# A change to a kernel

A Trainium2 kernel in Tile. Each change is traced through the code before it is run; then its result is given, and at the end why.

## The inputs

From the reference program:

~~~python
D_MODEL = 1024
BATCH = 1
SEQ = 1024
DEPTH = 1
DEC_BATCH = 8
DEC_SEQ = 4
PAST_LEN = 8192
PAGE_SIZE = 128
MLSTM_WIDTH = D_MODEL // 2
MLSTM_HEADS = 4
MLSTM_DH = MLSTM_WIDTH // MLSTM_HEADS
MLSTM_CHUNK = 64
SGU_WIDTH = D_MODEL // 4
SGU_HEADS = 4
SGU_DH = SGU_WIDTH // SGU_HEADS
SGU_CHUNK = 128
POOL_WIDTH = D_MODEL - MLSTM_WIDTH - SGU_WIDTH
POOL_WINDOWS = (2, 4, 8, 16)
POOL_GROUPS = len(POOL_WINDOWS)
POOL_DG = POOL_WIDTH // POOL_GROUPS
POOL_BUF = max(POOL_WINDOWS) - 1
PEER_HEADS = 8
PEER_NKEYS = 128
PEER_EXPERTS = PEER_NKEYS ** 2
PEER_TOPK = 16
PEER_DQ = 256
PEER_DK = PEER_DQ // 2
PEER_BLOCK = 128
ALPHA = (2 * DEPTH) ** 0.25
BETA = (8 * DEPTH) ** -0.25
LN_EPS = 1e-5
IN_COLS = 4 * MLSTM_WIDTH + 2 * MLSTM_HEADS + 2 * SGU_WIDTH + POOL_WIDTH
IN_SPLITS = [int(s) for s in np.cumsum([MLSTM_WIDTH] * 4 + [2 * MLSTM_HEADS] + [SGU_WIDTH] * 2 + [POOL_WIDTH])[:-1]]
kernel_name = 'hymba_mlstm_sgu_pool_peer_deepnorm_step'
~~~

The reference program's inputs, by name, type and shape:

~~~text
x_prompt: float32 [1, 1024, 1024]
x_sample: float32 [8, 4, 1024]
state_mlstm_C: float32 [1, 8, 4, 128, 128]
state_mlstm_n: float32 [1, 8, 4, 128]
state_mlstm_m: float32 [1, 8, 4]
state_pool: float32 [1, 8, 15, 256]
c_prompt: float32 [1, 1024]
c_sample: float32 [8, 1024]
w_ada: float32 [1, 1024, 6144]
b_ada: float32 [1, 6144]
w_in: float32 [1, 1024, 2824]
b_gate: float32 [1, 8]
mh_g: float32 [1, 512]
sgu_g: float32 [1, 256]
sgu_b: float32 [1, 256]
w_s: float32 [1, 4, 128, 128]
b_s: float32 [1, 4, 128]
w_pool: float32 [1, 4, 64, 64]
pool_scale: float32 [1, 256]
w_o: float32 [1, 1024, 1024]
ln1_g: float32 [1, 1024]
ln1_b: float32 [1, 1024]
w_pq: float32 [1, 1024, 2048]
peer_keys: float32 [1, 8, 2, 128, 128]
peer_u: float32 [1, 16384, 1024]
peer_v: float32 [1, 16384, 1024]
ln2_g: float32 [1, 1024]
ln2_b: float32 [1, 1024]
~~~

## The kernel

This version passes the check below. Parts that the changes do not touch are left out, as marked.

~~~python
from contextlib import ExitStack
import concourse.bass as bass
import concourse.tile as tile
from concourse import mybir
from concourse._compat import with_exitstack
F32 = mybir.dt.float32
F16 = mybir.dt.float16
BF16 = mybir.dt.bfloat16
I32 = mybir.dt.int32
U32 = mybir.dt.uint32
U16 = mybir.dt.uint16
AF = mybir.ActivationFunctionType
ALU = mybir.AluOpType
AX = mybir.AxisListType
P = 128
D = 1024
KD = D // P
NT = 8
NS = 32
NB = 8
H = 4
DH = 128
EPS = 1e-5
# ... lines 24 to 50 stand in the diff
NCAND = sum(n for _, n in CANDS)
def _cand_blocks():
# ... lines 53 to 63 left out
def kernel_body(ctx: ExitStack, tc: tile.TileContext, A, O):
    nc = tc.nc
    mm, tr = nc.tensor.matmul, nc.tensor.transpose
    V, S = nc.vector, nc.scalar
    small = ctx.enter_context(tc.tile_pool(name="small", bufs=1))
    dram = ctx.enter_context(tc.tile_pool(name="dram", bufs=1, space=bass.MemoryType.DRAM))
    psum = ctx.enter_context(tc.tile_pool(name="psum", bufs=1, space=bass.MemoryType.PSUM))
    class Scope:
        def __init__(self, name, side=None):
            self.cm = tc.tile_pool(name=name, bufs=1, side=side)
            self.pool = self.cm.__enter__()
        def close(self):
            self.cm.__exit__(None, None, None)
        def tile(self, name, shape, dtype=F32, bufs=1, tag=None):
            return self.pool.tile(list(shape), dtype, name=name, tag=tag or name, bufs=bufs)
    cur = {"front": Scope("front"), "proj": Scope("proj"), "rows": Scope("rows", "right")}
    def fin(name, n=D):
        if "fin" in cur:
            return cur["fin"].tile(name, (P, n), F32, BUFS[n], f"fin{n}")
        return xslab(name, (P, n)) if n == D else stream(name, (P, n))
    def run(*parts):
        busy = [0.0, 0.0, 0.0]
        parts = [[0.0, i, g, None] for i, g in enumerate(parts)]
        now = 0.0
        late = False
        while parts:
            if "late" in ready and not late:
# ... lines 91 to 97 stand in the diff
            now = p[0]
            ahead = AHEAD.get(p[2].__name__, 0)
            tc.cur_priority -= ahead
            c = next(p[2], "end")
            tc.cur_priority += ahead
            if c == "end":
                parts.remove(p)
            elif c[0] == "wait":
                p[3] = c[1]
            else:
                end = now
                for e in range(3):
                    if c[e]:
                        busy[e] = max(busy[e], now) + c[e]
                        end = max(end, busy[e])
                p[0] += (end - now) * next(w for k, w in reversed(PHASES) if k is None or k in ready).get(p[2].__name__, 1.0)
    def xslab(name, shape=(P, D), dtype=F32):
        return cur["front"].tile(name, shape, dtype, BUFS["x"], "x")
    def slab(name, shape=(P, D), dtype=F32):
        return cur["front"].tile(name, shape, dtype, BUFS["s"], "s")
    def stream(name, shape=(P, D)):
        return cur["front"].tile(name, shape, F32, BUFS["ws"], "ws")
    def half(name, shape=(P, 528), dtype=F32):
        return cur["front"].tile(name, shape, dtype, BUFS["h"], "h")
    W = {}
    def bank(name, shape=(P, 512)):
        return psum.tile(list(shape), F32, name=name, tag="f", bufs=5)
    def keep(name, shape, dtype=F32, bufs=1):
        return small.tile(list(shape), dtype, name=name, tag=name, bufs=bufs)
    def work(name, shape, dtype=F32, bufs=1):
        return cur["front"].tile(name, shape, dtype, bufs)
    def load(name, src, dtype=F32, alloc=None):
        t = (alloc or work)(name, src.shape, dtype)
        nc.sync.dma_start(t, src)
        return t
    ada_d = dram.tile([9, 6 * D], F32, name="ada_d")
# ... lines 134 to 139 stand in the diff
    SH2, G1, SC2, G2 = 2048, 3072, 4096, 5120
    cT = half("cT", (P, KD, 32))
    nc.sync.dma_start(cT, A["cT"])
    ident = load("ident", A["ident"], alloc=keep)
    ce = half("ce", (P, KD, 32))
    S.activation(ce, cT, AF.Exp, scale=-1.0)
    V.tensor_scalar(ce, ce, 1.0, None, op0=ALU.add)
# ... lines 147 to 150 left out
    held = {}
    def g_ada(bi):
        cols = [c0 + e for c0 in ((0, 1024), (3072, 2048), (4096, 5120))[bi] for e in (0, 512)]
        ps = bank("ps_ada")
        ab = held[bi] = stream("adab", (P, 512))
# ... lines 156 to 202 left out
                u = cur["proj"].tile("w", (P, kk, w), F32, BUFS["w"])
# ... lines 204 to 206 left out
            u = cur["proj"].tile("w", (P, 2, kk, w), F16, BUFS["w"])
# ... lines 208 to 219 left out
        ps = ((0, 0),) if len(w) == 1 else ((0, 0), (0, 1), (1, 0))
# ... lines 221 to 226 left out
    C = {}
    def load_consts():
        W["g"] = load("w_g", A["w_g"])
        for nm in ("bgT", "cmask", "cmask_s", "id4", "mhgT", "mneg_s", "keep_s", "bmask_s"):
# ... lines 231 to 236 left out
    def load_mix_consts():
        mt = cur["proj"].tile
        C["band"] = load("band", A["band0"], alloc=mt)
        for nm in ("bandp", "band_s", "bandb_s", "psT", "wpool", "wsT", "wsT_s"):
            C[nm] = load(nm, A[nm], alloc=mt)
        for nm in ("sgu_g", "sgu_b"):
            C[nm] = mt(nm, [P, 256])
            nc.sync.dma_start(C[nm], A[nm].to_broadcast([P, 256]))
        for nm, n in (("wsT", P), ("wsT_s", NS)):
            nc.gpsimd.affine_select(out=C[nm], in_=C[nm], pattern=[[0, 4], [1, n]], compare_op=ALU.is_ge, fill=0.0,
                                    base=0, channel_multiplier=-1)
        for nm, n in (("bs", P), ("bs_s", NS)):
            b = C[nm] = mt(nm, [P, 2, n])
            for e in range(2):
                for c in range(2):
                    nc.sync.dma_start(b[64 * e:64 * e + 64, c, :], A[nm][2 * c + e:2 * c + e + 1, :].to_broadcast([64, n]))
# ... lines 253 to 257 left out
    ready = set()
    X_ = {}
    def modulated(t):
        n = NS if t == NT else P
        X = xslab("X", (P, KD, n))
        if t < NT:
            nc.sync.dma_start(X, A["xT"][t])
            for k in range(KD):
                S.activation(X[:, k, :], X[:, k, :], AF.Identity, scale=adaT[:, k % 4, 2 + k // 4, 0:1],
                             bias=adaT[:, k % 4, k // 4, 0:1])
        else:
            nc.sync.dma_start(X, A["xT_s"])
            for k in range(KD):
                x3 = X[:, k, :].rearrange("p (b i) -> p b i", b=NB)
                for a, op in ((1, ALU.mult), (0, ALU.add)):
                    V.tensor_tensor(out=x3, in0=x3,
                                    in1=adaT[:, k % 4, 2 * a + k // 4, 1:9].unsqueeze(2).to_broadcast([P, NB, 4]), op=op)
        pg = bank("pg", (P, 8))
        for k in range(KD):
# ... lines 277 to 284 stand in the diff
    def rstd_of(mv, n, g, eps=EPS):
        v = mv[:n, :, 1]
# ... lines 287 to 289 left out
        V.tensor_scalar(ve, v, eps, None, op0=ALU.add)
        V.tensor_scalar(y.bitcast(I32), ve.bitcast(I32), 1, None, op0=ALU.arith_shift_right)
        V.tensor_scalar(y.bitcast(I32), y.bitcast(I32), -1.0, float(0x5F3759DF), op0=ALU.mult, op1=ALU.add)
        for i in range(3):
            V.tensor_mul(y2, y, y)
            V.tensor_mul(y2, y2, ve)
            V.tensor_scalar(y2, y2, -0.5, 1.5, op0=ALU.mult, op1=ALU.add)
            V.tensor_mul(v if i == 2 else y, y, y2)
    def heads(a):
# ... lines 299 to 305 stand in the diff
        if j < 2:
            for h in range(H):
                product(bh[:, h, :n], t, w, slice(h * P, h * P + P))
            S.activation(dh[:, :, :n], bh[:, :, :n], AF.Copy, scale=f * DH ** -0.5 if j == 0 else f)
        else:
            product(b[:n], t, w)
# ... lines 312 to 318 stand in the diff
                d3 = d[:n, 0:512]
                S.activation(d3, b[:n], AF.Exp, scale=-f)
                S.activation(d3, d3, AF.Ln, bias=1.0)
                S.activation(d3, d3, AF.Exp, scale=-1.0)
        if t == 0:
            held[j, "qkvo"] = d
        elif j < 2:
# ... lines 326 to 345 stand in the diff
            for j, d in enumerate((qT, kT)):
                nc.sync.dma_start(heads(d[:, 0:512])[:, :, :n], heads(qkvo_d[t, :, j, :])[:, :, :n])
            V.memset(VT[:n, :, 128:129], 1.0)
            nc.sync.dma_start(VT[:n, :, 0:128], heads(qkvo_d[t, :n, 2, :]))
        qT, kT = (heads(d[:, 0:512]) for d in (qT, kT))
# ... lines 351 to 355 left out
        R = work("rows", [4, 6, P], bufs=1)
# ... lines 357 to 361 left out
        S.activation(t0, t0, AF.Exp, scale=-1.0)
        S.activation(t0, t0, AF.Ln, bias=1.0)
        V.scalar_tensor_tensor(out=lf, in0=lf, scalar=0.0, in1=t0, op0=ALU.min, op1=ALU.subtract)
        yield 1.8, 0.3, 0.5 * MB
        kb = C["keep_s"] if smp else C["ones"]
        V.tensor_tensor_scan(out=rb, data0=kb[:, :n], data1=lf, initial=0.0, op0=ALU.mult, op1=ALU.add)
# ... lines 368 to 387 left out
        V.tensor_tensor(out=seg(RT[:, 2, :n]), in0=mpb, in1=seg(rm), op=ALU.subtract)
        S.activation(RT[:, 2, :n], RT[:, 2, :n], AF.Exp)
        V.tensor_tensor(out=seg(RT[:, 1, :n]), in0=seg(RT[:, 0, :n]), in1=mend.to_broadcast([4, nb, L]), op=ALU.subtract)
        S.activation(RT[:, 1, :n], RT[:, 1, :n], AF.Exp)
        dec = work("dec", [4, nb] if smp else [4, 1], bufs=1) if not smp else work("dec_s", [4, nb])
        V.tensor_tensor(out=dec.unsqueeze(2), in0=mp.unsqueeze(2), in1=mend, op=ALU.subtract)
        S.activation(dec, dec, AF.Exp)
        mn = work("m_s" if smp else "m", [4, nb], bufs=2)
        V.tensor_tensor(out=mn.unsqueeze(2), in0=seg(rb)[:, :, L - 1:L], in1=mend, op=ALU.add)
        m_prev[t + 1] = mn
        dg = work("dg_s" if smp else "dg", [4, 4, nb], bufs=1)
        V.tensor_tensor(out=dg, in0=dec.unsqueeze(1).to_broadcast([4, 4, nb]),
                        in1=C["id4"].unsqueeze(2).to_broadcast([4, 4, nb]), op=ALU.mult)
# ... lines 401 to 409 left out
        TT = work("TT", [P, 4, 4], bufs=2)
# ... lines 411 to 426 left out
        pK = bank("pK", (P, H, P))
# ... lines 428 to 435 stand in the diff
            pi = bank("pi", (P, 2, 129))
            for j in range(2):
                mm(pi[:n, j, :], lhsT=WP[:n, 2 * hh + j, :n], rhs=VT[:n, 2 * hh + j, 0:129], start=True, stop=True)
# ... lines 439 to 442 left out
        else:
# ... lines 444 to 457 left out
            for hh in range(2):
# ... lines 459 to 462 left out
                for j in range(2):
                    h = 2 * hh + j
                    V.scalar_tensor_tensor(out=Cst[:, h, 0:129], in0=Cst[:, h, 0:129], scalar=dc[:, h:h + 1],
                                           in1=pc[:, j, :], op0=ALU.mult, op1=ALU.add)
# ... lines 467 to 483 stand in the diff
        for h in range(H):
# ... lines 485 to 501 stand in the diff
        if t == 0:
# ... lines 503 to 505 left out
        return half("YA", (P, 4, P)) if h == 0 else heads(cur["proj"].tile("out", (P, 512), F32, 2))
    def y_done(t, h, Y):
        n = NS if t == NT else P
        if t > 0:
            nc.sync.dma_start(ycat_d[t, :, 4 * h:4 * h + 4, :n], Y[:, :, :n])
        ready.add(("y", t, h))
# ... lines 512 to 524 stand in the diff
        mv = keep("mv", [P, 4, 2], bufs=2)
        for g in range(4):
            V.bn_stats(st[:n, g, :], pv4[:, g, :])
        for g in range(4):
# ... lines 529 to 536 stand in the diff
        if smp:
# ... lines 538 to 570 left out
        Y = y_tile(t, 1)
        pb = bank("pb", (P, 2, P))
        ws = C["wsT_s"] if smp else C["wsT"]
# ... lines 574 to 579 left out
        py = bank("py", (P, 2, P))
# ... lines 581 to 584 left out
        V.tensor_tensor(out=Y[:, 2:4, :n], in0=py[:, :, :n], in1=C["psT"].unsqueeze(2).to_broadcast([P, 2, n]), op=ALU.mult)
# ... lines 586 to 592 left out
        mm(pd, lhsT=C["ones"], rhs=dg.rearrange("p h b -> p (h b)"), start=True, stop=True)
# ... lines 594 to 619 left out
        V.tensor_tensor(out=nq.rearrange("p h (b i) -> p h b i", b=NB),
                        in0=qT[:, :, :n].rearrange("p h (b i) -> p h b i", b=NB),
                        in1=nT.unsqueeze(3).to_broadcast([P, H, NB, 4]), op=ALU.mult)
# ... lines 623 to 638 left out
    def bc_row(name, col, t, alloc=slab, n=D):
        s = alloc(name)
        if t < NT:
            nc.sync.dma_start(s[:, 0:n], ada_d[0:1, col:col + n].to_broadcast([P, n]))
        else:
            for i in range(4):
                nc.sync.dma_start(s[i:NS:4, 0:n], ada_d[1:9, col:col + n])
        return s
# ... lines 647 to 652 left out
    rank = keep("rank16", [P, 3, 16, 16], F16)
    for e in range(3):
# ... lines 655 to 668 stand in the diff
        for t in ts:
            for h in range(2):
                yield from wait(("y", t, h))
# ... lines 672 to 674 left out
        for e in range(2):
            for t in ts:
                py[t, e] = bank("py")
            for k in range(0, KD, 2):
                w = stream("wo", (P, 2, 512))
                nc.sync.dma_start(w, A["w_o"][k * P:(k + 2) * P, e * 512:e * 512 + 512].rearrange("(k p) c -> p k c", p=P))
                for t in ts:
                    for j in range(2):
                        mm(py[t, e][:ns[t]], lhsT=Y_[t][:, k + j, :ns[t]], rhs=w[:, j, :], start=(k + j == 0),
                           stop=(k + j == KD - 1))
                yield 1.72 * len(ts), 0, 0.5 * MB
# ... lines 686 to 692 stand in the diff
            n = ns[t]
            x = slab("x")
# ... lines 695 to 699 left out
            if t < NT:
                x2T = X2[t] = slab("x2T", (P, KD, P))
                for e in range(2):
                    pt = bank("pt", (P, 4, P))
                    for j in range(4):
                        k = 4 * e + j
                        tr(pt[:, j, :], z[t][:, k * P:(k + 1) * P], ident)
                        S.activation(x2T[:, k, :], pt[:, j, :], AF.Identity, scale=GB[:, 0, k:k + 1], bias=GB[:, 1, k:k + 1])
# ... lines 708 to 719 stand in the diff
                    pt = bank("pt", (P, 4, P))
# ... lines 721 to 725 left out
    def g_route(ts, early=False):
# ... lines 727 to 770 left out
    def g_choice(ts, early=False):
# ... lines 772 to 802 left out
        V.tensor_tensor(out=DI[:, :, 1:16], in0=TF[:, :, 1:16], in1=TF[:, :, 0:15], op=ALU.subtract)
# ... lines 804 to 817 left out
        V.tensor_tensor(out=G, in0=PV, in1=PV[:, :, 0:1].to_broadcast([n, nh, 16]), op=ALU.subtract)
# ... lines 819 to 827 left out
        V.tensor_tensor(out=GE, in0=over(PF[:, 0]), in1=steps(0), op=ALU.is_ge)
        V.tensor_tensor(out=OF, in0=GE, in1=steps(1), op=ALU.mult)
        V.tensor_tensor(out=PR[:, 0:8:2], in0=PR[:, 0:8:2], in1=GE, op=ALU.mult)
        total(OF)
        yield 0, 2.8, 0
        V.tensor_tensor(out=PF[:, 1], in0=PF[:, 0], in1=OF[:, :, 0, :], op=ALU.subtract)
        V.tensor_tensor(out=GE, in0=over(PF[:, 1]), in1=steps(2), op=ALU.is_ge)
        V.tensor_tensor(out=PR[:, 1:8:2], in0=PR[:, 1:8:2], in1=GE, op=ALU.mult)
        total(PR)
        V.scalar_tensor_tensor(out=IF, in0=PR[:, 0:8:2, 0, :], scalar=float(P), in1=PR[:, 1:8:2, 0, :], op0=ALU.mult,
                               op1=ALU.add)
# ... lines 839 to 841 left out
    scale = keep("scale", [P, 4])
# ... lines 843 to 845 left out
        S.activation(t, t, AF.Abs, scale=32.0)
        S.activation(u, u, AF.Abs)
        V.tensor_add(t, t, u)
        V.tensor_reduce(out=scale[:, 0:1], in_=t, axis=AX.X, op=ALU.max)
        e = scale[:, 0:1].bitcast(I32)
        V.tensor_scalar(e, e, 0x7F800000, None, op0=ALU.bitwise_and)
# ... lines 852 to 858 left out
    def g_x_split(i, t):
        x2T = X2[t]
        d = slab("xs", (P, 2, KD, P), F16)
# ... lines 862 to 867 stand in the diff
        if "rep" not in C:
            C["rep"] = sc.tile("rep", [P, P, BB], F16)
            V.tensor_copy(C["rep"], iota16.unsqueeze(2).to_broadcast([P, P, BB]))
        IF, G = (top[t][2][:, e].rearrange("p h j -> p (h j)") for e in range(2))
        pt = bank("ptg", (P, 2, P))
# ... lines 873 to 879 left out
        fl = sc.tile("fl", [P, P], F32, 2)
        V.tensor_copy(fx[:, 0:2, :], ix)
        V.tensor_scalar(fx[:, 2, :], pt[:, 1, :], SG_, None, op0=ALU.mult)
        V.scalar_tensor_tensor(out=fx[:, 3, :], in0=pt[:, 1, :], scalar=SG_, in1=fx[:, 2, :], op0=ALU.mult,
                               op1=ALU.subtract)
        V.tensor_copy(fl, fx[:, 3, :])
        yield 0.4, 1.0, 0
# ... lines 887 to 901 stand in the diff
                    for e in range(2):
                        mm(pg[:, j, :], lhsT=ab[:, 0, :, t4 + j], rhs=ab[:, 1 + e, :, t4 + j], start=(e == 0), stop=(e == 1))
                t0 = b * BB % TB + t4
                for e in range(2):
                    S.activation(gs[e][:, :, t0:t0 + 4].rearrange("p c t -> p t c"), pg[:, :, 64 * e:64 * e + 64], AF.Copy)
                yield 0.6, 1.1, 0.4 * MB
# ... lines 908 to 931 stand in the diff
                V.scalar_tensor_tensor(out=us[:, 1], in0=u, scalar=SU, in1=us[:, 0], op0=ALU.mult, op1=ALU.subtract)
        pv3 = A["peer_v"].rearrange("(a b) d -> a b d", b=P)
# ... lines 934 to 939 left out
        def sp_v(x):
            if x in VR:
                v = VR.pop(x)
# ... lines 943 to 959 stand in the diff
                                   op1=ALU.mult)
# ... lines 961 to 983 left out
                E[i] = cur["fin"].tile(f"e{i}", (P, D))
# ... lines 985 to 989 left out
        def end(i):
# ... lines 991 to 999 stand in the diff
        ng = nch // GROUP
# ... lines 1001 to 1014 left out
        nv = 0
        last = None
        for j, op in enumerate(ops):
            if last:
                (coef if last[0] == "s" else acc)(*last[1:])
                if last[:3] == ("o", ng - 1, 1):
# ... lines 1021 to 1031 stand in the diff
                sp_v(nv)
                ld_v(nv + 2)
                nv += 1
# ... lines 1035 to 1041 stand in the diff
    fold = load("fold", A["fold"], alloc=keep)
    it32 = half("iota128", (P, P))
# ... lines 1044 to 1052 left out
        s = cur["rows"].tile("row", (P, D), F32, NROW)
# ... lines 1054 to 1056 left out
    def u_items(t):
# ... lines 1058 to 1060 left out
        x2 = cur["rows"].tile("x2u", [P, D])
# ... lines 1062 to 1071 left out
        def step(k):
            if not smp and k % 16 == 0:
# ... lines 1074 to 1080 stand in the diff
            yield lambda k=k: step(k)
        def finish():
# ... lines 1083 to 1100 left out
    def v_items(t):
        smp = t == NT
        cT_, iT = coef[t]
        pv = [psum.tile([P, 512], F32, name=f"acc{e}", tag=f"acc{e}", bufs=1) for e in range(2)]
        nj = 8 if smp else 32
        hold = {}
        for j in range(nj):
            for q in range(4):
                def step(j=j, q=q):
# ... lines 1110 to 1121 left out
                    def use():
                        for e in range(2):
                            mm(pv[e][32 * q:32 * q + 32, :], lhsT=l, rhs=s[:, e * 512:e * 512 + 512], start=(j == 0),
                               stop=(j == nj - 1), skip_group_check=True)
                    return use
                yield step
        def finish():
# ... lines 1129 to 1141 stand in the diff
                    mm(b[:NS], lhsT=fold, rhs=fs[e], start=True, stop=True)
                    src.append(b)
# ... lines 1144 to 1149 left out
    R = {}
    def load_rows():
        for nm in ("g2", "ln1_g", "ln1_b", "ln2_g", "ln2_b"):
            R[nm] = cur["fin"].tile("r_" + nm, (P, D))
            nc.sync.dma_start(R[nm], (ada_d[0:1, G2:G2 + D] if nm == "g2" else A[nm]).to_broadcast([P, D]))
    def alpha_x1(x, n):
        V.scalar_tensor_tensor(out=x[:n], in0=x[:n], scalar=ALPHA, in1=R["ln1_g"][:n], op0=ALU.mult, op1=ALU.mult)
        V.scalar_tensor_tensor(out=x[:n], in0=R["ln1_b"][:n], scalar=ALPHA, in1=x[:n], op0=ALU.mult, op1=ALU.add)
    ahead = {}
    def g_ahead(t):
# ... lines 1160 to 1162 left out
        ahead[t] = x, bc_row("g2s", G2, t, lambda nm: cur["fin"].tile(nm, (P, D))) if t == NT else R["g2"]
        yield
        yield
        alpha_x1(x, n)
# ... lines 1167 to 1193 stand in the diff
            V.scalar_tensor_tensor(out=x1[:n], in0=x1[:n], scalar=ALPHA, in1=r[:n], op0=ALU.mult, op1=ALU.mult)
            V.tensor_add(z[:n, c], z[:n, c], x1[:n])
# ... lines 1196 to 1198 left out
        for e in range(2):
            c = slice(e * 512, e * 512 + 512)
            r = par_row("ln2_g", c)
            V.tensor_mul(z[:n, c], z[:n, c], r[:n])
            r = par_row("ln2_b", c)
# ... lines 1204 to 1212 stand in the diff
        cur["build"] = Scope("build")
        ready.add("build")
# ... lines 1215 to 1220 stand in the diff
        cur["build"].close()
        cur["front"].close()
        cur["dense"] = Scope("dense")
        cur["fin"] = Scope("fin")
        cur["front"] = Scope("late")
        ready.add("late")
        BUFS["ws"] = 2
        BUFS["s"] = 5
        BUFS["t"] = 2
        dense = g_dense(cur["dense"])
        while "last" not in ready:
            yield next(dense)
        flush(0)
        cur["front"].close()
# ... lines 1235 to 1245 stand in the diff
            for t in ts:
                if j == 0:
# ... lines 1248 to 1255 left out
    def g_even():
        for t in range(0, NT + 1, 2):
            yield from g_rec(t)
    def g_odd():
        for t in range(1, NT, 2):
            yield from g_rec(t)
    def g_gates():
        yield from wait("build")
        for i, t in enumerate(DENSE):
            yield from wait(("routed", t))
# ... lines 1266 to 1272 stand in the diff
    def g_mixed():
        yield from wait(("ada", 2))
        before = None
        for ts in FRONT:
            if before:
                yield from wait(("routing", before[0]))
            yield from g_mix(ts)
            ready.add(("mixed", ts[0]))
            before = ts
        yield from wait("late")
        for ts in BACK:
            yield from g_mix(ts)
            ready.add(("mixed", ts[0]))
            yield from wait(("routed", ts[-1]))
    def g_routed():
        for ts in FRONT + BACK:
            yield from wait(("mixed", ts[0]))
            ready.add(("routing", ts[0]))
            yield from g_route(ts, early=(ts[0] == 0))
    def g_chosen():
        for ts in list(FRONT) + list(BACK):
            yield from wait(("scored", ts[0]))
            yield from g_choice(ts, early=(ts[0] == 0))
            if ts == FRONT[-1]:
# ... lines 1297 to 1308 stand in the diff
        nu = nv = iu = iv = 0
        soon = iter(())
        done = []
        while todo or us or vs or done:
            if us is None and todo and (todo[0], 0) in ready and len(done) < 2:
                t = todo.pop(0)
                us, iu = list(u_items(t)), 0
                nu = len(us) - 1
            if vs is None and done:
                vs, iv = list(v_items(done[0])), 0
                nv = len(vs) - 1
# ... lines 1320 to 1341 stand in the diff
                if R and iv >= nv - 24 and iv % 4 == 0:
# ... lines 1343 to 1349 stand in the diff
                yield from wait(need or (todo[0], 0))
# ... lines 1351 to 1358 stand in the diff
_OUTS = {
# ... lines 1360 to 1430 left out
def kernel(**inputs):
# ... lines 1432 to 1434 left out
    nc = bacc.Bacc("TRN2", target_bir_lowering=False, num_devices=1)
# ... lines 1436 to 1442 stand in the diff
    Cp = o["C_p"]
# ... lines 1444 to 1452 left out
~~~

## The check

Each version is built for the chip and then run in the instruction-level simulator with its race detector on. The run must end, and the outputs must be finite and agree with the reference within bounds. A version can fail by a data race, a semaphore race, a deadlock, NaN or inf, wrong values, a read of memory that it has not written, or a refusal by the build. The simulator fills memory that was never written with NaN and refuses most reads of bytes that still belong to an earlier tile. Tile gives a tile its slot at its first write; tiles of one tag take their slots in the order in which the code first writes them, while other ready work may be reordered; a deadlock over slots is found when the kernel is built.

## Change 1, to the kernel above

~~~diff
--- before.py
+++ after.py
@@ -24,27 +24,34 @@
 ALPHA = 2.0 ** 0.25
 FAR = 1.0e4
 LOW = -3.0e38
-BUFS = {"ws": 3, "x": 2, "s": 6, "h": 8, "w": 3, "t": 4, D: 1, D // 2: 2}
+BUFS = {"ws": 5, "x": 2, "s": 6, "h": 8, "w": 3, "t": 4, D: 1, D // 2: 2}
 LAG = 4
-AHEAD = {}
-AHEAD_U, AHEAD_V, AHEAD_F = 0, 0, 4000
+AHEAD = {"g_mixed": 1000, "g_routed": 1000, "g_even": 1000, "g_odd": 1000}
+SPLIT = 1
+COND = "ada", 0
+EARLY = "proj", "gate"
+LATE = 0
+HOLD = {}
+AHEAD_S, AHEAD_U, AHEAD_V, AHEAD_F = 2000, 2000, 2000, 4000
+NORM, NORM4, KWA, MHA = 0, 0, 0, 0
 PHASES = (
-    (None, {"g_main": 1.0, "g_even": 0.7, "g_odd": 0.7, "g_mixed": 0.5, "g_routed": 0.5, "g_gather": 0.7}),
+    (None, {"g_main": 0.96, "g_even": 0.72, "g_odd": 0.72, "g_mixed": 0.5, "g_routed": 0.5, "g_gather": 0.66}),
     (("routed", 0), {"g_main": 1.0, "g_even": 0.6, "g_odd": 0.6, "g_mixed": 0.6, "g_routed": 0.6, "g_gather": 0.5}),
     ("build", {"g_gates": 0.7, "g_even": 0.5, "g_odd": 0.5, "g_mixed": 0.5, "g_routed": 0.5, "g_gather": 0.7}),
     ("late", {"g_gather": 0.8}),
 )
-NROW = 7
+NROW = 5
 MB = 2.78
-GATHERED = (0, 1, 6, 7, NT)
-DENSE = (2, 3, 4, 5)
-PASSES = [0, 1], [2, 3, 4, 5, 6, 7, 8]
-FRONT = [0, 1], [2, 3], [4, 5], [6]
-BACK = [7, NT],
+GATHERED = (0,1,6,7,NT)
+DENSE = (2,3,4,5)
+PASSES = [0],[1,2,3,4,5,6,7,8]
+FRONT = [0],[1],[2,3],[4,5],[6]
+BACK = [7,NT],
 ND = len(DENSE) * P
 TB = 32
 BB = 16
 NL = 6
+PRE = [4 * g + 3 for g in range(32)]
 GROUP = 4
 SW, SU, SV, SG_, SC = 2.0 ** 8, 2.0 ** 8, 2.0 ** 6, 2.0 ** 12, 0.25
 CANDS = [(j, 16 // (j + 1)) for j in range(16)]
@@ -91,7 +98,7 @@
                 late = True
                 now = max(busy)
                 for x in parts:
-                    x[0] = now
+                    x[0] = now if x[2].__name__ == "g_gather" else now + LATE
             p = min(x for x in parts if x[3] is None or x[3] in ready)
             if p[3] is not None:
                 p[0], p[3] = max(p[0], now), None
@@ -134,6 +141,7 @@
     ycat_d = dram.tile([NT + 1, P, KD, P], F32, name="ycat_d")
     G_d = dram.tile([ND // TB, P, P, TB], F32, name="G_d")
     qkvo_d = dram.tile([NT + 1, P, 4, 512], F32, name="qkvo_d")
+    sd_d = dram.tile([max(len(PRE), 1), P, ND], F32, name="sd_d")
     xd_d = dram.tile([len(DENSE), P, 2, KD, P], F16, name="xd_d")
     x1_d = dram.tile([NT + 1, P, D], F32, name="x1_d")
     x2_d = dram.tile([NT + 1, P, D], F32, name="x2_d")
@@ -277,8 +285,8 @@
             mm(pg[:n, :], lhsT=X[:, k, :n], rhs=W["g"][:, k, :], start=(k == 0), stop=(k == KD - 1))
         S.activation(gates[:n, t, :], pg[:n, :], AF.Copy)
         X_[t] = [X]
-        if t not in PASSES[0]:
-            d = cur["proj"].tile(f"X{t}", (P, 2, KD, n), F16)
+        if SPLIT or t not in PASSES[0]:
+            d = cur["proj"].tile(f"X{t if t > 1 else 6 + t}", (P, 2, KD, n), F16)
             X_[t] = [d[:, 0], d[:, 1]]
             S.activation(d[:, 0], X, AF.Copy)
             V.tensor_sub(d[:, 1], X, d[:, 0])
@@ -299,7 +307,7 @@
         return a.rearrange("p (h c) -> p h c", h=H)
     def g_proj(t, j, w):
         n = NS if t == NT else P
-        f = 1.0 if t in PASSES[0] else 1.0 / SW
+        f = 1.0 / SW if SPLIT or t not in PASSES[0] else 1.0
         d = half("QKVO"[j]) if t == 0 else cur["proj"].tile("out", (P, 512), F32, 2)
         b = bank("pj")
         dh, bh = heads(d[:, 0:512]), heads(b)
@@ -312,7 +320,7 @@
             if j == 2 and t == 0:
                 d4 = heads(d)
                 V.memset(d4[:, :, 128:129], 1.0)
-                S.activation(d4[:, :, 0:128], bh, AF.Copy)
+                S.activation(d4[:, :, 0:128], bh, AF.Copy, scale=f)
             elif j == 2:
                 S.activation(d[:n], b[:n], AF.Copy, scale=f)
             else:
@@ -326,20 +334,20 @@
             nc.sync.dma_start(heads(qkvo_d[t, :, j, :])[:, :, :n], dh[:, :, :n])
         else:
             nc.sync.dma_start(qkvo_d[t, :n, j, :], d[:n])
-        if j == 3:
-            ready.add(("proj", t))
-        yield 6.9 if t in PASSES[0] else 5.2, 0, 0.25 * MB
+        if j >= 2:
+            ready.add((("proj", "gate")[j - 2], t))
+        yield 5.2 if SPLIT or t not in PASSES[0] else 6.9, 0, 0.25 * MB
     gates = work("gates", [P, NT + 1, 8])
     def g_rec(t):
         if t > 0:
             yield from wait(("state", t - 1))
-        yield from wait(("proj", t))
+        yield from wait((EARLY[t > 1], t))
         smp = t == NT
         n = NS if smp else P
         nb = NB if smp else 1
         L = n // nb
         if t == 0:
-            qT, kT, VT, SG = (held.pop((j, "qkvo")) for j in range(4))
+            qT, kT, VT = (held.pop((j, "qkvo")) for j in range(3))
             VT = heads(VT)
         else:
             qT, kT, VT = half("Q"), half("K"), half("VT", (P, H, 132))
@@ -428,8 +436,12 @@
         for h in range(H):
             tr(pK[:n, h, :], kT[:, h, :n], ident)
         KW = half("KW", (P, 512))
-        V.tensor_tensor(out=KW[:n, :].rearrange("p (h d) -> p h d", h=H), in0=pK[:n],
-                        in1=TT[:n, 1, :].unsqueeze(2).to_broadcast([n, H, P]), op=ALU.mult)
+        if KWA:
+            for h in range(H):
+                S.activation(KW[:n, h * P:h * P + P], pK[:n, h], AF.Copy, scale=TT[:n, 1, h:h + 1])
+        else:
+            V.tensor_tensor(out=KW[:n, :].rearrange("p (h d) -> p h d", h=H), in0=pK[:n],
+                            in1=TT[:n, 1, :].unsqueeze(2).to_broadcast([n, H, P]), op=ALU.mult)
         yield 0.9, 0.6, 0
         HN = half("HN", (P, H, 132))
         for hh in range(2):
@@ -467,17 +479,18 @@
             if t == NT - 1:
                 nc.sync.dma_start(O["C_p"], Cst[:, :, 0:129])
             yield 0.9, 0.9, 0
+        ready.add(("state", t))
+        yield from wait(("gate", t))
         if t > 0:
             SG = half("SG")
             nc.sync.dma_start(SG[:n, 0:512], qkvo_d[t, :n, 3, :])
+        else:
+            SG = held.pop((3, "qkvo"))
         SG = SG[:n, 0:512]
-        ready.add(("state", t))
         dn = work("dn", [P, 4], bufs=1)
         V.scalar_tensor_tensor(out=dn[:n], in0=HN[:n, :, 128], scalar=-1.0, in1=TT[:n, 3, :], op0=ALU.mult, op1=ALU.max)
         V.tensor_tensor(out=dn[:n], in0=dn[:n], in1=HN[:n, :, 128], op=ALU.max)
         V.reciprocal(dn[:n], dn[:n])
-        V.tensor_tensor(out=HN[:n, :, 0:128], in0=HN[:n, :, 0:128], in1=dn[:n].unsqueeze(2).to_broadcast([n, H, 128]),
-                        op=ALU.mult)
         yield 0, 1.2, 0
         st = keep("st", [P, 4, 6], bufs=2)
         mv = keep("mv", [P, 4, 2], bufs=2)
@@ -485,17 +498,22 @@
             V.bn_stats(st[:n, h, :], HN[:n, h, 0:128])
         for h in range(H):
             V.bn_aggr(mv[:n, h, :], st[:n, h, :])
+        for _ in range(2):
+            V.tensor_mul(mv[:n, :, 1], mv[:n, :, 1], dn[:n])
         rstd_of(mv, n, 4)
-        for h in range(H):
-            V.tensor_scalar(HN[:n, h, 0:128], HN[:n, h, 0:128], mv[:n, h, 0:1], mv[:n, h, 1:2], op0=ALU.subtract,
-                            op1=ALU.mult)
+        V.tensor_mul(mv[:n, :, 1], mv[:n, :, 1], dn[:n])
+        normalize4(HN[:n, :, 0:128], HN[:n, :, 0:128], mv[:n])
         V.tensor_tensor(out=HN[:n, :, 0:128], in0=HN[:n, :, 0:128], in1=SG.rearrange("p (h d) -> p h d", h=H), op=ALU.mult)
         yield 0, 3.8, 0
         Y = y_tile(t, 0)
         pa = bank("pa", (P, H, P))
         for h in range(H):
             tr(pa[:, h, :n], HN[:n, h, 0:128], ident[:n, :n])
-        V.tensor_tensor(out=Y[:, :, :n], in0=pa[:, :, :n], in1=C["mhgT"].unsqueeze(2).to_broadcast([P, 4, n]), op=ALU.mult)
+        if MHA:
+            for h in range(H):
+                S.activation(Y[:, h, :n], pa[:, h, :n], AF.Copy, scale=C["mhgT"][:, h:h + 1])
+        else:
+            V.tensor_tensor(out=Y[:, :, :n], in0=pa[:, :, :n], in1=C["mhgT"].unsqueeze(2).to_broadcast([P, 4, n]), op=ALU.mult)
         y_done(t, 0, Y)
         yield 0.5, 0.6, 0
     def y_tile(t, h):
@@ -512,13 +530,13 @@
     def g_mixers(t, wvp, wu):
         smp = t == NT
         n = NS if smp else P
-        f = 1.0 if t in PASSES[0] else 1.0 / SW
+        f = 1.0 / SW if SPLIT or t not in PASSES[0] else 1.0
         mt = cur["proj"].tile
         pvp = bank("pvp")
         product(pvp[:n, :], t, wvp)
         pin[t] = work("pin", [P, 256], F32, 2)
         S.activation(pin[t][:n], pvp[:n, 256:512], AF.Copy, scale=f)
-        yield 6.9 if t in PASSES[0] else 5.2, 0, 0
+        yield 5.2 if SPLIT or t not in PASSES[0] else 6.9, 0, 0
         VN = mt("VN", [P, 4, 64])
         pv4 = pvp[:n, 0:256].rearrange("p (g d) -> p g d", g=4)
         st = keep("st", [P, 4, 6], bufs=2)
@@ -529,8 +547,7 @@
             V.bn_aggr(mv[:n, g, :], st[:n, g, :])
         rstd_of(mv, n, 4, EPS / f ** 2)
         vn = VN[:n]
-        for g in range(4):
-            V.tensor_scalar(vn[:, g, :], pv4[:, g, :], mv[:n, g, 0:1], mv[:n, g, 1:2], op0=ALU.subtract, op1=ALU.mult)
+        normalize4(vn, pv4, mv[:n])
         vf = vn.rearrange("p g d -> p (g d)")
         V.tensor_mul(vf, vf, C["sgu_g"][:n])
         V.tensor_add(vf, vf, C["sgu_b"][:n])
@@ -655,14 +672,32 @@
         nc.sync.dma_start(rk[:, e % 2], A["rank"][e:e + 1, :].to_broadcast([P, 256]))
         V.tensor_copy(rank[:, e].rearrange("p r j -> p (r j)"), rk[:, e % 2])
     X2 = {}
-    def ln_rows(z, n):
+    def normalize(out, x, mv):
+        if NORM and "fin2" not in ready:
+            V.scalar_tensor_tensor(out=mv[:, 0:1], in0=mv[:, 0:1], scalar=-1.0, in1=mv[:, 1:2], op0=ALU.mult, op1=ALU.mult)
+            S.activation(out, x, AF.Identity, scale=mv[:, 1:2], bias=mv[:, 0:1])
+        else:
+            V.tensor_scalar(out, x, mv[:, 0:1], mv[:, 1:2], op0=ALU.subtract, op1=ALU.mult)
+    def normalize4(out, x, mv):
+        if NORM4:
+            V.scalar_tensor_tensor(out=mv[:, :, 0], in0=mv[:, :, 0], scalar=-1.0, in1=mv[:, :, 1], op0=ALU.mult, op1=ALU.mult)
+        for h in range(H):
+            if NORM4:
+                S.activation(out[:, h], x[:, h], AF.Identity, scale=mv[:, h, 1:2], bias=mv[:, h, 0:1])
+            else:
+                V.tensor_scalar(out[:, h], x[:, h], mv[:, h, 0:1], mv[:, h, 1:2], op0=ALU.subtract, op1=ALU.mult)
+    def ln_rows(z, n, gb=None):
         st = keep("st", [P, 4, 6], bufs=2)
         mv = keep("mv", [P, 4, 2], bufs=2)
         for e in range(2):
             V.bn_stats(st[:n, e, :], z[:n, e * 512:e * 512 + 512])
         V.bn_aggr(mv[:n, 0, :], st[:n, 0:2, :])
         rstd_of(mv[:, 0:1, :], n, 1)
-        V.tensor_scalar(z[:n], z[:n], mv[:n, 0, 0:1], mv[:n, 0, 1:2], op0=ALU.subtract, op1=ALU.mult)
+        if gb:
+            V.scalar_tensor_tensor(out=z[:n], in0=z[:n], scalar=mv[:n, 0, 0:1], in1=gb[0][:n], op0=ALU.subtract, op1=ALU.mult)
+            V.scalar_tensor_tensor(out=z[:n], in0=z[:n], scalar=mv[:n, 0, 1:2], in1=gb[1][:n], op0=ALU.mult, op1=ALU.add)
+        else:
+            normalize(z[:n], z[:n], mv[:n, 0])
     def g_mix(ts):
         ns = {t: NS if t == NT else P for t in ts}
         py, z = {}, {}
@@ -686,7 +721,8 @@
             for t in ts:
                 if t not in z:
                     z[t] = slab("z")
-                g = bc_row("g1", G1 + e * 512, t, stream, 512)
+                if t == ts[0] or t == NT:
+                    g = bc_row("g1", G1 + e * 512, t, stream, 512)
                 V.tensor_mul(z[t][:ns[t], e * 512:e * 512 + 512], py[t, e][:ns[t]], g[:ns[t], 0:512])
         for t in ts:
             Y_.pop(t)
@@ -708,12 +744,21 @@
                 yield 1.8, 0, 0
             if t in DENSE:
                 yield from g_x_split(DENSE.index(t), t)
+            elif t < NT:
+                x2 = slab("x2")
+                for e in range(2):
+                    pt = bank("pt", (P, 4, P))
+                    for j in range(4):
+                        tr(pt[:, j, :], x2T[:, 4 * e + j, :], ident)
+                    S.activation(x2[:, e * 512:e * 512 + 512], pt.rearrange("p j c -> p (j c)"), AF.Copy)
+                nc.sync.dma_start(x2_d[t], x2)
+                yield 1.8, 0, 0.5 * MB
             else:
                 for col, op in ((SC2, ALU.mult), (SH2, ALU.add)):
                     r = bc_row("sc2", col, t)
                     V.tensor_tensor(out=z[t][:n], in0=z[t][:n], in1=r[:n], op=op)
                 nc.sync.dma_start(x2_d[t, :n, :], z[t][:n])
-                yield 0, 2.3, 1.5 * MB
+                yield 0, 2.3, 0.5 * MB
             if t == NT:
                 x2T = X2[t] = slab("x2T", (P, KD, P))
                 for e in range(2):
@@ -862,6 +907,7 @@
         S.activation(d[:, 0], x2T, AF.Copy, scale=scale[:, 0:1])
         V.scalar_tensor_tensor(out=d[:, 1], in0=x2T, scalar=scale[:, 0:1], in1=d[:, 0], op0=ALU.mult, op1=ALU.subtract)
         nc.sync.dma_start(xd_d[i], d)
+        ready.add(("split", t))
         yield 0, 1.2, 0.5 * MB
     def g_weights(i, t):
         sc = cur["build"]
@@ -887,15 +933,15 @@
         for b in range(P // BB):
             ab = sc.tile("ab", [P, 3, P, BB], F16, 2)
             f = [fx[:, j, b * BB:b * BB + BB].unsqueeze(1).to_broadcast([P, P, BB]) for j in range(4)]
-            eq = sc.tile("eq", [P, P, BB], F16)
+            eq = ab[:, 2]
             V.tensor_tensor(out=ab[:, 0], in0=C["rep"], in1=f[0], op=ALU.is_equal)
             V.tensor_tensor(out=eq, in0=C["rep"], in1=f[1], op=ALU.is_equal)
             V.tensor_tensor(out=ab[:, 1], in0=eq, in1=f[2], op=ALU.mult)
-            V.tensor_tensor(out=ab[:, 2, :, NL:], in0=eq[:, :, NL:], in1=f[3][:, :, NL:], op=ALU.mult)
+            V.tensor_tensor(out=eq[:, :, NL:], in0=eq[:, :, NL:], in1=f[3][:, :, NL:], op=ALU.mult)
             for j in range(NL):
-                S.activation(ab[:, 2, :, j], eq[:, :, j], AF.Copy, scale=fl[:, b * BB + j:b * BB + j + 1])
+                S.activation(eq[:, :, j], eq[:, :, j], AF.Copy, scale=fl[:, b * BB + j:b * BB + j + 1])
             if b * BB % TB == 0:
-                gs = [sc.tile("gs", [P, 64, TB], F32, 3) for _ in range(2)]
+                gs = [sc.tile("gs", [P, 64, TB], F32, 2) for _ in range(2)]
             for t4 in range(0, BB, 4):
                 pg = bank("pgm", (P, 4, P))
                 for j in range(4):
@@ -908,24 +954,54 @@
             if (b + 1) * BB % TB == 0:
                 for e in range(2):
                     nc.sync.dma_start(G_d[i * (P // TB) + b * BB // TB, :, 64 * e:64 * e + 64, :], gs[e])
+    def scores(ps, us, xd):
+        m = 0
+        for a, b in ((0, 0), (0, 1), (1, 0)):
+            for k in range(KD):
+                mm(ps, lhsT=us[a][:, k, :], rhs=xd[:, :, b, k, :], start=(m == 0), stop=(m == 23))
+                m += 1
+    def g_pre():
+        yield from wait("build")
+        for t in DENSE:
+            yield from wait(("split", t))
+        cur["xd"] = Scope("xd", "right")
+        xd = cur["xd"].tile("xd", [P, len(DENSE), 2, KD, P], F16)
+        C["xd"] = xd
+        for i in range(len(DENSE)):
+            nc.sync.dma_start(xd[:, i], xd_d[i])
+        for i, n in enumerate(PRE):
+            u = xslab("up", (P, KD, P))
+            nc.sync.dma_start(u, A["peer_uT"][n])
+            us = [half("us", (P, KD, P), F16) for _ in range(2)]
+            S.activation(us[0], u, AF.Copy, scale=SU)
+            V.scalar_tensor_tensor(out=us[1], in0=u, scalar=SU, in1=us[0], op0=ALU.mult, op1=ALU.subtract)
+            ps = bank("psd", (P, len(DENSE), P))
+            scores(ps, us, xd)
+            o = half("so", (P, ND))
+            S.activation(o, ps.rearrange("p i t -> p (i t)"), AF.Copy)
+            nc.sync.dma_start(sd_d[i], o)
+            yield 5.15, 1.1, 0.75 * MB
+        ready.add("pre")
     def g_dense(sc):
         nch = P
         npair = GROUP // 2
         U, US, GL, PS, COEF, VR, VS, ACC, PO = ({} for _ in range(9))
-        xd = sc.tile("xd", [P, len(DENSE), 2, KD, P], F16)
-        nc.sync.dma_start(xd, xd_d.rearrange("i p a k t -> p i a k t"))
+        xd = C["xd"]
         for i in range(len(DENSE)):
             ACC[i] = sc.tile(f"acc{i}", [P, D])
         def ld_g(q):
             if q < nch // 4:
                 w = GL[q] = sc.tile("g8", [P, ND // TB, 4, TB], F32, 2)
                 nc.sync.dma_start(w, G_d[:, :, 4 * q:4 * q + 4, :].rearrange("b p c t -> p b c t"))
-        def ld_u(n):
-            if n < nch:
+        todo = [n for n in range(nch) if n not in PRE]
+        def ld_u(i):
+            if i < len(todo):
+                n = todo[i]
                 U[n] = sc.tile("u", [P, KD, P], F32, 2)
                 nc.sync.dma_start(U[n], A["peer_uT"][n])
-        def sp_u(n):
-            if n < nch:
+        def sp_u(i):
+            if i < len(todo):
+                n = todo[i]
                 u = U.pop(n)
                 us = US[n] = sc.tile("us", [P, 2, KD, P], F16, 2)
                 S.activation(us[:, 0], u, AF.Copy, scale=SU)
@@ -943,17 +1019,21 @@
                 vs = VS[x] = sc.tile("vs", [P, 2, 2, 512], F16, 2 * npair)
                 S.activation(vs[:, 0], v, AF.Copy, scale=SV)
                 V.scalar_tensor_tensor(out=vs[:, 1], in0=v, scalar=SV, in1=vs[:, 0], op0=ALU.mult, op1=ALU.subtract)
+        def ld_s(n):
+            if n in PRE:
+                PS[n] = sc.tile("act", [P, ND], F32, 3)
+                nc.sync.dma_start(PS[n], sd_d[PRE.index(n)])
         def mm_s(n):
             us = US.pop(n)
-            ps = PS[n] = bank("psd", (P, len(DENSE), P))
-            m = 0
-            for a, b in ((0, 0), (0, 1), (1, 0)):
-                for k in range(KD):
-                    mm(ps, lhsT=us[:, a, k, :], rhs=xd[:, :, b, k, :], start=(m == 0), stop=(m == 23))
-                    m += 1
+            PS[n] = bank("psd", (P, len(DENSE), P))
+            scores(PS[n], (us[:, 0], us[:, 1]), xd)
         def coef(n):
-            ps = PS.pop(n).rearrange("p i t -> p (i t)")
-            t = sc.tile("act", [P, ND], F32, 2)
+            ps = PS.pop(n)
+            if n in PRE:
+                t = ps
+            else:
+                ps = ps.rearrange("p i t -> p (i t)")
+                t = sc.tile("act", [P, ND], F32, 3)
             S.activation(t, ps, AF.Gelu, scale=scale[:, 1:2])
             t3 = t.rearrange("p (b t) -> p b t", t=TB)
             V.scalar_tensor_tensor(out=t3, in0=t3, scalar=scale[:, 2:3], in1=GL[n // 4][:, :, n % 4, :], op0=ALU.mult,
@@ -991,9 +1071,7 @@
             z = ACC[i]
             V.tensor_mul(z, z, R["g2"])
             V.tensor_add(z, z, E[i])
-            ln_rows(z, P)
-            V.tensor_mul(z, z, R["ln2_g"])
-            V.tensor_add(z, z, R["ln2_b"])
+            ln_rows(z, P, (R["ln2_g"], R["ln2_b"]))
             nc.sync.dma_start(O["y_p"][DENSE[i] * P:(DENSE[i] + 1) * P, :], z)
         E = {}
         more = ready_end()
@@ -1021,11 +1099,14 @@
                     end(last[3])
             if op[0] == "s":
                 n = op[1]
-                ld_u(n + 2)
                 if n % 4 == 1:
                     ld_g(n // 4 + 1)
-                mm_s(n)
-                sp_u(n + 1)
+                ld_s(n + 1)
+                if n not in PRE:
+                    i = todo.index(n)
+                    ld_u(i + 2)
+                    mm_s(n)
+                    sp_u(i + 1)
             else:
                 out(*op[1:])
             if j >= len(ops) - 8 or (op[-1] % 2 and (op[0] == "o" or n < GROUP)):
@@ -1035,7 +1116,12 @@
             if j > len(ops) - 60 and j % 3 == 0:
                 next(more, None)
             last = op
-            yield (5.15, 1.77 + 2.2, 3.7) if op[0] == "s" else (2.58, 0.66, 0)
+            if op[0] == "o":
+                yield 2.58, 0.66, 0
+            elif op[1] in PRE:
+                yield 0, 2.9, 3.0
+            else:
+                yield 5.15, 1.77 + 2.2, 3.7
         acc(*last[1:])
         end(last[3])
         yield 0, 5, 0
@@ -1074,7 +1160,7 @@
                 V.tensor_copy(ii[:, k:k + 16], IF[:, k:k + 16])
             s = gather("peer_u", ii[:, k:k + 1])
             def use():
-                V.tensor_tensor_reduce(out=s, in0=s, in1=x2, scale=1.0, scalar=0.0, op0=ALU.mult, op1=ALU.add,
+                V.scalar_tensor_tensor(out=s, in0=s, scalar=1.0, in1=x2, op0=ALU.mult, op1=ALU.mult,
                                        accum_out=sv[:, k:k + 1])
             return use
         for k in range(NS if smp else P):
@@ -1129,13 +1215,10 @@
             src = pv
             if smp:
                 src = []
-                if R:
-                    f = cur["fin"].tile("zf", (P, D))
-                    fs = [f[:, 0:512], f[:, 512:1024]]
-                else:
-                    fs = [fin("fsum", 512) for _ in range(2)]
+                f = cur["rows"].tile("row", (P, D), F32, NROW)
+                fs = [f[:, 0:512], f[:, 512:1024]]
                 for e in range(2):
-                    V.tensor_copy(fs[e], pv[e])
+                    (S.activation(fs[e], pv[e], AF.Copy) if e else V.tensor_copy(fs[e], pv[e]))
                 yield 0, 1.2, 0
                 for e in range(2):
                     b = bank("pfold")
@@ -1167,27 +1250,25 @@
         yield
     def g_finish(t, n, src):
         x, g2 = ahead.pop(t)
-        z = cur["fin"].tile("zf", (P, D))
+        z = cur["rows"].tile("row", (P, D), F32, NROW) if t == NT else cur["rows"].tile("z", (P, D))
         for e in range(2):
             c = slice(e * 512, e * 512 + 512)
             V.tensor_mul(z[:n, c], src[e][:n], g2[:n, c])
         yield 0, 1.2, 0
         V.tensor_add(z[:n], z[:n], x[:n])
         yield 0, 1.2, 0
-        ln_rows(z, n)
-        yield 0, 3, 0
-        V.tensor_mul(z[:n], z[:n], R["ln2_g"][:n])
-        yield 0, 1.2, 0
-        V.tensor_add(z[:n], z[:n], R["ln2_b"][:n])
+        ln_rows(z, n, (R["ln2_g"], R["ln2_b"]))
+        yield 0, 4.2, 0
         nc.sync.dma_start(O["y_s"] if t == NT else O["y_p"][t * P:(t + 1) * P, :], z[:n])
         yield 0, 1.2, 1.5
     def finish_tile(t, n, src):
-        z = bc_row("g2", G2, t, fin)
+        z = cur["rows"].tile("z", (P, D))
+        for e in range(2):
+            S.activation(z[:n, e * 512:e * 512 + 512], src[e][:n], AF.Copy)
         for e in range(2):
             c = slice(e * 512, e * 512 + 512)
-            V.tensor_mul(z[:n, c], src[e][:n], z[:n, c])
-        for e in range(2):
-            c = slice(e * 512, e * 512 + 512)
+            r = bc_row("g2", G2 + e * 512, t, lambda nm: fin(nm, 512), 512)
+            V.tensor_mul(z[:n, c], z[:n, c], r[:n, 0:512])
             x1 = fin("x1f", 512)
             nc.sync.dma_start(x1[:n], x1_d[t, :n, c])
             r = par_row("ln1_g", c)
@@ -1204,9 +1285,8 @@
             V.tensor_add(z[:n, c], z[:n, c], r[:n])
         nc.sync.dma_start(O["y_s"] if t == NT else O["y_p"][t * P:(t + 1) * P, :], z[:n])
     def g_main():
+        yield from g_ada(0)
         load_consts()
-        load_mix_consts()
-        yield from g_ada(0)
         for ts in PASSES:
             yield from g_first(ts)
         cur["proj"].close()
@@ -1215,6 +1295,7 @@
         for t in DENSE:
             yield from wait(("weights", t))
         yield from wait("chosen")
+        yield from wait("pre")
         for t in (NT - 1, NT):
             yield from wait(("y", t, 0))
         flush(0)
@@ -1235,11 +1316,12 @@
         cur["fin"].close()
         cur["fin"] = Scope("fin2")
         load_rows()
-        with tc.manual_schedule():
-            yield from dense
+        yield from dense
     def g_first(ts):
-        split = ts is not PASSES[0]
+        split = SPLIT or ts is not PASSES[0]
         w = load_block(0, split=split)
+        if ts is PASSES[0]:
+            load_mix_consts()
         for j in range(4):
             wn = load_block(j * 512 + 512 if j < 3 else 2312, split=split)
             yield 0, 4.5 if split else 0, 2 * MB
@@ -1266,7 +1348,7 @@
             yield from g_weights(i, t)
             ready.add(("weights", t))
     def g_cond():
-        yield from wait(("ada", 0))
+        yield from wait(COND)
         yield from g_ada(1)
         yield from g_ada(2)
         yield from g_scale()
@@ -1297,12 +1379,14 @@
                 ready.add("chosen")
         ready.add("last")
     pend = []
+    def sooner(ahead, f):
+        tc.cur_priority -= ahead
+        r = f()
+        tc.cur_priority += ahead
+        return r
     def flush(n):
         while len(pend) > n:
-            ahead, use = pend.pop(0)
-            tc.cur_priority -= ahead
-            use()
-            tc.cur_priority += ahead
+            sooner(*pend.pop(0))
     def g_gather():
         todo = list(GATHERED)
         t = us = vs = None
@@ -1320,22 +1404,22 @@
             need = None
             if us:
                 need = ("routed", t) if iu == nu else (t, 7 if t == NT else iu // 16)
-            if us and need in ready and (not vs or iu * nv <= 1.4 * iv * nu):
+            if us and need in ready and (not vs or iu * nv <= 1.4 * (iv - HOLD.get(t, 0) * nv) * nu):
                 if iu == nu:
                     flush(0)
-                    tc.cur_priority -= AHEAD_F
-                    us[-1]()
-                    tc.cur_priority += AHEAD_F
+                    sooner(AHEAD_F, us[-1])
                     us = None
                     done.append(t)
                     continue
-                pend.append((AHEAD_U, us[iu]()))
+                pend.append((AHEAD_U, sooner(AHEAD_S, us[iu])))
                 iu += 1
                 c = 0, 1.14, 1.46
             elif vs:
                 if iv == nv:
                     flush(0)
-                    yield from vs[-1]()
+                    end = vs[-1]()
+                    while (x := sooner(AHEAD_F, lambda: next(end, None))):
+                        yield x
                     vs = None
                     done.pop(0)
                     continue
@@ -1343,7 +1427,7 @@
                     if iv == nv - 24:
                         soon = g_ahead(done[0])
                     next(soon, None)
-                pend.append((AHEAD_V, vs[iv]()))
+                pend.append((AHEAD_V, sooner(AHEAD_S, vs[iv])))
                 iv += 1
                 c = 0.43, 0, 1.46
             else:
@@ -1351,8 +1435,8 @@
                 continue
             flush(LAG)
             yield c
-    run(g_main(), g_even(), g_odd(), g_gates(), g_cond(), g_mixed(), g_routed(), g_chosen(), g_gather())
-    for nm in ("fin", "dense", "rows"):
+    run(g_main(), g_even(), g_odd(), g_gates(), g_pre(), g_cond(), g_mixed(), g_routed(), g_chosen(), g_gather())
+    for nm in ("fin", "dense", "xd", "rows"):
         cur[nm].close()
 def wait(key):
     yield "wait", key
@@ -1436,7 +1520,7 @@
     arrays = _arrays(np, inputs)
     A = {k: nc.dram_tensor(f"in_{k}", v.shape, F32, kind="ExternalInput").ap() for k, v in arrays.items()}
     O = {k: nc.dram_tensor(f"out_{k}", s, F32, kind="ExternalOutput").ap() for k, s in _OUTS.items()}
-    with tile.TileContext(nc) as tc:
+    with tile.TileContext(nc, schedule_with_timeline_sim=True) as tc:
         kernel_body(tc, A, O)
     r = run_bass_kernel_spmd(nc, [{f"in_{k}": v for k, v in arrays.items()}], core_ids=[0]).results[0]
     o = {k: np.asarray(r[f"out_{k}"]) for k in _OUTS}
~~~

### Trace

1. The diff, in order.
- Constants: `BUFS["ws"]` 3→5, `NROW` 7→5, `PASSES` becomes `[0],[1,...,8]`, `FRONT` gains `[0],[1]`, and `SPLIT = 1` and `PRE` (32 chunks) are new.
- `run` and DRAM: `LATE` is added to some start times, and `sd_d` [32, P, 512] is new.
- `modulated`: with `SPLIT` every t gets a split tile, tag `X{t if t > 1 else 6 + t}` in `proj`.
- `g_proj`/`g_rec`: scale `f`, the keys "proj" and "gate", a later fetch of `SG`, and `dn` folded into the variance.
- `normalize`, `normalize4`, and `ln_rows` with `gb`.
- `g_mix`: `g1` shared between row tiles, and `x2_d` written from transposes of `x2T`.
- `g_weights`: `eq` aliases `ab[:, 2]`, and `gs` goes 3→2.
- `g_pre`: pool `xd` on the right, tags x and h, banks `psd`. `g_dense`: reads `C["xd"]` and `sd_d`, and `act` goes 2→3.
- Finish and gather: `z` and `row` tiles in `rows`, `sooner`, and an accumulating `scalar_tensor_tensor`.
- `g_main`: `g_ada(0)` comes first, mixer constants load later, "pre" is awaited, and the manual schedule is dropped.

2. Names. `normalize4` is defined below `g_rec` and `g_mixers`, but those are generators first stepped in `run(...)` at the end of the body, after the definition. `KWA`, `MHA`, `NORM` and `NORM4` are all 0, so only the existing vector branches are live. This closes.

3. Normalisation algebra. The removed multiply gave HN·dn. The new code takes mean and variance of raw HN, multiplies the variance by `dn` twice, takes rstd, and multiplies by `dn` once more: (HN − mean)·dn·rstd(var·dn²). `dn` is the reciprocal of a maximum that includes both signs of the column, hence positive. Shapes are [n,4] against [n,4]. The result equals the old one.

4. The gate of tile 0. `EARLY[t > 1]` gives "proj" for t = 0 and 1, "gate" from 2 on. "proj" is added at j = 2, when Q, K and V exist in `held`; `SG` is popped only after `wait(("gate", t))`, which j = 3 adds after `held[3, "qkvo"]` is set. Right for t = 0.

5. `ln_rows` with `gb`: (z − mean)·g, then ·rstd + b. This equals the old order, and each instruction has one [P,1] scalar and two SBUF inputs at partition 0. It closes.

6. `eq = ab[:, 2]`: the `f[2]` product into `ab[:, 1]` reads `eq` before it is scaled in place. Columns NL on go to the vector multiply and columns 0 to 5 to the scalar copies, each covering its own range once. Tile tracks these accesses, so the alias holds.

7. `g_pre`. Who writes `xd` before the scores? `g_x_split` issues the DMA to `xd_d[i]` and then adds ("split", t); the generator waits for all four, then loads. Scores 24 matmuls: three pairs times eight k, start at m = 0, stop at m = 23, into one bank of 512 fp32. `sd_d[i]` is written for `PRE[i]` and read at `PRE.index(n)`; `g_main` waits for "pre" before building the dense part. For n = 3, `ld_s(3)` runs at n = 2; for n = 127, at n = 126. `coef` applies Gelu in place on the loaded tile. `todo.index(n)` is only reached for n outside `PRE`. These close. The pool stack also closes: `xd` opens on the right above `rows` and is closed before it.

8. The split tiles. The lines are
`d = cur["proj"].tile(f"X{t if t > 1 else 6 + t}", (P, 2, KD, n), F16)` and `X_[t] = [d[:, 0], d[:, 1]]`.
The condition `SPLIT or ...` is always true. `Scope.tile` uses `tag or name` with `bufs=1`, so the name is the tag and each tag has one slot. Names by t: 0→X6, 1→X7, 2→X2, 3→X3, 4→X4, 5→X5, 6→X6, 7→X7, 8→X8.
Two pairs share a slot: (0, 6) and (1, 7). Is the first of each pair finished before the second is written?

9. Pair (0, 6). Pass one is `[0]`; `g_first` for it runs all four j and the mixers before `g_first([1..8])` starts. Every reader of tile 0's X6 is therefore earlier in the code than the first write of tile 6's X6. Slot reuse is an ordinary wait.

10. Pair (1, 7). Both lie in pass two. `g_first` runs `for j in range(4)` outside and `for t in ts` inside, with the modulation under `if j == 0`. The body of that branch, within lines 1248–1255, is left out, but its place under `j == 0` puts the creation of all the pass's tiles in the first trip.
Trip j = 0: t = 1 writes X7 and multiplies with block 0; t = 2 to 6 follow; t = 7 asks for X7 again through `S.activation(d[:, 0], X, AF.Copy)`.
Trip j = 1: `g_proj(1, 1, w)` calls `product(...)` for t = 1, the operand being `X_[1]`, the old X7. The same happens at j = 2 and j = 3, and `g_mixers(1, ...)` reads it through `product(pvp[:n, :], t, wvp)`.
So the first X7 has readers at j = 1, 2, 3 and in the mixers, all later in the code than the first write of the second X7.

11. Can the scheduler run those readers first? A tile's release depends on all of its accessors, so tile 7's write needs tile 1's products for j = 1 to 3 and its mixers. Those products write banks `pj` and `pvp` of tag "f" (five slots), whose first writes follow code order. At j = 0, tile 7's own product `g_proj(7, 0)` opens a `pj` bank that comes earlier in that order than tile 1's j = 1 bank. Its first write is a matmul reading tile 7's X7, which has not got a slot.
The cycle: second X7 waits for the release of the first; that waits for tile 1's j = 1 product; its bank waits behind tile 7's j = 0 bank; that waits for the second X7. No reordering outside a tag breaks it. Even the `out` tag (two slots) repeats the same order.

12. Is the naming harmless under the old split of passes? With `[0, 1]` first, both low tiles would be done before 6 and 7. Here tile 1 has moved into pass two while the name still maps it to X7, so the cycle is on every schedule.

13. Remaining places. `tensor_tensor_reduce` becomes `scalar_tensor_tensor` with (s·1)·x2 and an accumulator output, the same products; the sum of the accumulator rests on the builder's semantics. The shared `g1` row is loaded for `ts[0]` and reloaded for NT, so pairs (2,3), (4,5) and (7,NT) get right rows.

14. Forecast: the slot cycle on tag X7 is met while the schedule is built, ahead of any value or race, and is certain from the printed loop nest. The build should report a deadlock.

Verdict before the run: it deadlocks (chance of passing: 8 in 100).

### Result

The version deadlocked.

~~~text
DeadlockException: Deadlock detected!
Tile w_1051 (needed by I-1054, InstActivation from kernel.py::221) is waiting for a slot of tag 'w' (without tag= or offset=, a tile's tag is its name) of pool 'proj' (bufs=3); all of that tag's slots are held by w_1024, w_1033, w_1042.
Tile X7_2213 (needed by I-2214, InstActivation from kernel.py::291) is waiting for a slot of tag 'X7' (without tag= or offset=, a tile's tag is its name) of pool 'proj' (bufs=1); all of that tag's slots are held by X7_1088.
Tile CT_s_7147 (needed by I-7148, InstDMACopy from kernel.py::617) is waiting for a slot of tag 'x' of pool 'front' (bufs=2); all of that tag's slots are held by X_2193, X_2407.
Tile wf_2639 (needed by I-2640, InstDMACopy from kernel.py::219) is waiting for a slot of tag 's' of pool 'front' (bufs=6); all of that tag's slots are held by wf_1052, wf_1056, wf_2626, wf_2630, wf_2635, x2T_1547.
Tile wpq_2648 (needed by I-2649, InstDMACopy from kernel.py::783) is waiting for a slot of tag 'ws' of pool 'front' (bufs=5); all of that tag's slots are held by wpq_2370, wpq_2388, wpq_2458, wpq_2577, wpq_2611.
Tile keys_2608 (needed by I-2609, InstDMACopy from kernel.py::778) is waiting for a slot of tag 'keys' (without tag= or offset=, a tile's tag is its name) of pool 'front' (bufs=2); all of that tag's slots are held by keys_2367, keys_2455.
If the tiles on a line above must be live at the same time, raise bufs= for their tag or give some of them another tag.
  line 1523, in kernel: with tile.TileContext(nc, schedule_with_timeline_sim=True) as tc:
~~~

## Trying a fix

Steps 10 to 12 found this fault: X7_2213 is tile 7's split tile, X7_1088 is tile 1's, held in the one slot. PASSES must put tile 1 in pass one; a tag X1 would add 4 KiB per partition to proj.

~~~diff
--- before.py
+++ after.py
@@ -45,5 +45,5 @@
 GATHERED = (0,1,6,7,NT)
 DENSE = (2,3,4,5)
-PASSES = [0],[1,2,3,4,5,6,7,8]
+PASSES = [0, 1], [2, 3, 4, 5, 6, 7, 8]
 FRONT = [0],[1],[2,3],[4,5],[6]
 BACK = [7,NT],
~~~

Both first owners of X6 and X7 now finish all four projections and the mixers before pass two writes those tags, so each reuse is an ordinary wait and no slot is added. The passes equal those of the passing kernel. The remaining risk is a second fault behind the deadlock: another slot cycle around g_pre or the rows pool, or a race under the dropped manual schedule. Chance of passing: 66 in 100.

The patched version passed the check.

The run confirms that tags X6 and X7 can stay shared once tile 1 is in pass one; it does not show which further waits closed the cycle, and the patched version was not run on a chip. The patch cures the fault for the check, giving up the change's one-tile first pass. "PASSES must put tile 1 in pass one" is too strong: the name in `modulated` is another place, untested, with space unproven.

## Why change 1 failed

The deciding rule is in the language and the code: tiles of one tag share its `bufs` slots, and `Scope.tile` takes the name as tag with `bufs=1`. A slot is free only after all accessors of its tile. Before the change tiles 0 and 1 made no split tile, being in `PASSES[0]`, and the later ones had a tag each under `X{t}`.

On a chip. The build stops while the instructions are being ordered, so no program exists and nothing reaches a chip.

The trace in hindsight. The forecast of a deadlock was right. Step 10 decided it, and step 9's finding that the pair (0, 6) is safe agrees: no X6 line appears in the message.

Step 11's cycle through tag "f" is not shown: the message lists no psum tag, but it does list tag w, which the trace did not consider. A likely link is that the next weight block needs a slot whose readers include tile 7's products, while tile 1's products with later blocks are what would free X7. The message neither confirms nor excludes either link. Step 10 rested on left-out lines for the creation under `if j == 0`; the message settles that the two tiles meet. Step 13 left the accumulator's sum to the builder's semantics; the patched version keeps that line and passed.

To carry over. When a change regroups loop passes and tiles take their tag from a name computed from the index, list the name for every index and check that when a tile of a tag is first written, the earlier tiles of that tag still to be read in later trips are fewer than its slots, unless those reads can run first without waiting on the new tile.
